# A change to a kernel

A Trainium2 kernel in raw Bass. Each change is traced through the code before it is run; then its result is given, and at the end why.

## The inputs

From the reference program:

~~~python
D_MODEL = 1024
BATCH = 1
SEQ = 256
DEPTH = 2
N_A = DEPTH // 2
N_B = DEPTH - N_A
D_FF = 2816
D_RNN = 1280
N_GATE_BLOCKS = 5
GATE_BW = D_RNN // N_GATE_BLOCKS
CONV_WIDTH = 4
LRU_C = 8.0
N_HEADS = 16
HEAD_DIM = D_MODEL // N_HEADS
DILATION_PAIRS = ((128, 1), (512, 4), (2048, 16))
N_GROUPS = len(DILATION_PAIRS)
DEEPNORM_ALPHA = float((2 * DEPTH) ** 0.25)
DEEPNORM_BETA = float((8 * DEPTH) ** -0.25)
LN_EPS = 1e-5
NEG_INF = -1e30
N_META = 16
CHUNK = 128
PAD = (-N_META) % CHUNK
RET_HEADS = 4
RET_DK = 48
RET_DV = 96
RET_QK = RET_HEADS * RET_DK
RET_W = RET_HEADS * RET_DV
POOL_WINDOWS = (2, 4, 8, 16)
POOL_GROUP = 64
POOL_W = len(POOL_WINDOWS) * POOL_GROUP
FOX_HEADS = 6
FOX_DH = 64
FOX_W = FOX_HEADS * FOX_DH
D_MIX = RET_W + POOL_W + FOX_W
IN_SPLITS = (RET_QK, RET_QK, RET_W, RET_W, POOL_W, FOX_W, FOX_W, FOX_W, FOX_HEADS)
D_IN = sum(IN_SPLITS)
D_FF_2 = -(-8 * D_MODEL // (3 * 256)) * 256
ROPE_BASE = 10000.0
NEG_INF_2 = -1e30
def setup_inputs(seed=0):
    out = dict(first_inputs(seed))
    for name, value in second_inputs(seed + 1).items():
        if name != "x":
            out[name + "_2"] = value
    return out
def setup_inputs(seed=0):
    import zlib
    import numpy as np
    out = dict(_drawn_inputs(seed))
    spreads = {}
    factors = {'rg_conv_b': 5.294,
     'rg_gate_b': 8.0,
     'ln_emb_g_2': 5.212,
     'ln_emb_b_2': 5.05,
     'ret_gn_g_2': 8.0,
     'ln1_g_2': 3.87,
     'ln1_b_2': 3.765,
     'ln2_g_2': 4.111,
     'ln2_b_2': 3.903}
    for name, (base, spread) in spreads.items():
        noise = np.random.default_rng([zlib.crc32(name.encode()), seed]).standard_normal(out[name].shape)
        drawn = base * np.exp(spread * noise) if base else spread * noise
        out[name] = __import__('jax').numpy.asarray(drawn.astype(out[name].dtype))
    for name, factor in factors.items():
        out[name] = (out[name] * factor).astype(out[name].dtype)
    return out
~~~

## The kernel

This version passes the check below. Parts that the changes do not touch are left out, as marked.

~~~python
import numpy as np
import concourse.bass as bass
from concourse import mybir
P = 128
D = 1024
KD = D // P
SEQ = 256
META = 16
TOK = SEQ + META
FF = 2816
KF = FF // P
HALF_F = KF // 2
# ... lines 13 to 20 left out
H_PARTS = ((0, 5), (5, 8), (8, 10))
# ... lines 22 to 29 left out
TOKEN_TILES = (slice(0, P), slice(P, SCORES))
# ... lines 31 to 56 left out
MIX_SLOT = {t: s for s, t in enumerate(MIX_ORDER)}
# ... lines 58 to 83 left out
class Stage:
    def __init__(self, name, chunks, tiles, units):
        self.name, self.chunks, self.tiles, self.units = name, chunks, tiles, units
        self.cols = tiles * P
        self.n0 = self.u0 = 0
def plan():
# ... lines 90 to 95 left out
        s += [Stage(f"mix{l}", WIN_TILES, KD, WIN_TILES), Stage(f"mixo{l}", KD, MIX_K, KD)] + ffn(4 + l)
    n, u = 0, SLOTS
    for st in s:
        st.n0, st.u0 = n, u
        n += st.chunks
        u += st.units
    for a, b in zip(s, s[1:]):
        a.next = b
    s[-1].next = None
    return s
def build(nc, x_in, meta_in, par_in, con_in, bias_in, con2_in, poolw_in, weights, out):
    fp32, fp32r = mybir.dt.float32, mybir.dt.float32r
    ALU, ACT = mybir.AluOpType, mybir.ActivationFunctionType
    AX = mybir.AxisListType
    stages = plan()
    by_name = {st.name: st for st in stages}
    first = -(-nc.sbuf_base // 32) * 32
    slab_bytes = nc.sbuf_usable_end - first - 64
    slab = nc.sbuf_tensor("slab", [P, slab_bytes // 4], fp32)
    slab.__enter__()
    cursor = [first]
    def place(name, free, dtype=fp32):
        t = nc.alloc_sbuf_tensor_at(name, [P, *free], dtype, offset=cursor[0])
        cursor[0] += -(-4 * int(np.prod(free)) // 32) * 32
        assert cursor[0] <= first + slab_bytes, name
        return t
    raw = [place(f"raw{i}", [CHUNK]) for i in range(SLOTS)]
    whi = [place(f"whi{i}", [CHUNK], fp32r) for i in range(SLOTS)]
    wlo = [place(f"wlo{i}", [CHUNK], fp32r) for i in range(SLOTS)]
    x_split = place("x_split", [2, KD, TOK], fp32r)
# ... lines 126 to 134 stand in the diff
    h_hi, h_lo = h_split[:, 0], h_split[:, 1]
    con = place("con", [3 * P])
    ident, ones_d, ones_head = con[:, 0:P], con[:, P:2 * P], con[:, 2 * P:3 * P]
    par = place("par", [N_PAR])
    ab = place("ab", [N_LN * KD])
    eps = place("eps", [1])
    sums = place("sums", [2, TOK])
    msq = place("msq", [3])
    var_t = place("var_t", [3])
    std_t = place("std_t", [3])
    rstd_t = place("rstd_t", [3])
    spare = place("spare", [1])
    frow = place("frow", [2, TOK])
    sgate = place("sgate", [2, TOK])
    prod = place("prod", [2, TOK])
    spc = place("spc", [KR])
    nspc = place("nspc", [KR])
    lser = place("lser", [5, KR])
    mix_at = cursor[0]
    uc = place("uc", [KR, SEQ])
    dec = place("dec", [KR, SEQ])
    tnh = place("tnh", [KR, SEQ])
    ybr = place("ybr", [KR, SEQ])
    cursor[0] = mix_at
    kT = place("kT", [KD, SEQ])
    v_tok = place("v_tok", [2, D])
    qT = place("qT", [2, GROUPS, SEQ])
    dist = place("dist", [GROUPS, SCORES])
    s_even = place("s_even", [2, GROUPS, SCORES])
# ... lines 164 to 169 left out
    cursor[0] = hhi_at + KD * TOK * 4
    s_odd = place("s_odd", [2, GROUPS, SCORES])
    assert cursor[0] <= hlo_at
    s_pair = (s_even, s_odd)
    cursor[0] = mix_at
# ... lines 175 to 180 left out
    cursor[0] = sq_at
    upad = place("upad", [2, CONV - 1 + SEQ])
    a2 = place("a2", [KR // 2, SEQ])
    cursor[0] = sq_at
    small = place("small", [2, 2, SEQ])
    whole = place("whole", [2, 2, SEQ])
    cursor[0] = sq_at
    osb = place("osb", [RET_HEADS, TOK])
    vf_at = cursor[0]
# ... lines 190 to 194 left out
    assert cursor[0] <= hhi_at
    cursor[0] = vf_at
    vr = place("vr", [3, TOK])
    cursor[0] = r_at
# ... lines 199 to 202 left out
    cursor[0] = hhi_at + MIX_K * TOK * 4
# ... lines 204 to 206 left out
    assert cursor[0] <= hlo_at
    cursor[0] = hlo_at + MIX_K * TOK * 4
    c_parts = place("c_parts", [TOK], fp32r)
    rot_in_at = cursor[0]
    rot_in = place("rot_in", [4, TOK])
    rtmp = place("rtmp", [2, TOK])
    rot_at = cursor[0]
    rot = place("rot", [4, TOK])
    assert cursor[0] <= hlo_at + KF * TOK * 4
    cursor[0] = rot_at
    sqh = place("sqh", [RET_HEADS, TOK])
    cursor[0] = rot_in_at
    vr_tok = place("vr_tok", [3, RET_HEADS * RET_DV])
    assert cursor[0] <= rot_at
# ... lines 221 to 223 left out
    def sem(name):
        s = nc.semaphore(name)
        sems.append(s)
        return s.__enter__()
    x_landed = [sem(f"x_landed{i}") for i in range(2)]
    par_landed = sem("par_landed")
    inputs_in = sem("inputs_in")
    zeros = sem("zeros")
    bias_landed = sem("bias_landed")
    con2_landed = sem("con2_landed")
    raw_landed = [sem(f"raw_landed{i}") for i in range(SLOTS)]
    w_hi_done = sem("w_hi_done")
    w_lo_done = sem("w_lo_done")
    chunk_used = sem("chunk_used")
    acc_free = sem("acc_free")
    x_hi_done = sem("x_hi_done")
    x_ready = sem("x_ready")
    ax_done = sem("ax_done")
    gate_done = sem("gate_done")
    small_out = sem("small_out")
    gate_whole = sem("gate_whole")
    up_whole = sem("up_whole")
    prod_done = sem("prod_done")
    half_added = sem("half_added")
    h_hi_done = sem("h_hi_done")
    h_ready = sem("h_ready")
    mean_done = sem("mean_done")
    shift_done = sem("shift_done")
    shifted = sem("shifted")
    ax_shifted = sem("ax_shifted")
# ... lines 254 to 260 stand in the diff
    var_ready = sem("var_ready")
    std_done = sem("std_done")
    rstd_done = sem("rstd_done")
    spread = sem("spread")
    xn_done = sem("xn_done")
    y_done = sem("y_done")
    out_landed = sem("out_landed")
    dve_step = sem("dve_step")
    act_step = sem("act_step")
    ser_e = sem("ser_e")
    spc_done = sem("spc_done")
    u_raw = sem("u_raw")
    pad_zero = sem("pad_zero")
    conv_done = sem("conv_done")
    u_hi_done = sem("u_hi_done")
    u_ready = sem("u_ready")
    tanh_done = sem("tanh_done")
    iu_done = sem("iu_done")
    dec_done = sem("dec_done")
    a2_done = sem("a2_done")
    v_arg = sem("v_arg")
    v_root = sem("v_root")
    gelu_done = sem("gelu_done")
    rg_prod = sem("rg_prod")
    rg_hi = sem("rg_hi")
    rg_ready = sem("rg_ready")
    vT_done = sem("vT_done")
    v_copied = sem("v_copied")
    round_scored = sem("round_scored")
    round_biased = sem("round_biased")
# ... lines 291 to 328 left out
    block = block_guard.__enter__()
# ... lines 330 to 343 left out
    def ahead(st, i, j):
        cols = st.cols
        if isinstance(i, int) and SLOTS * i + j + AHEAD >= st.chunks:
            if st.next is None:
                return None
            cols = st.next.cols
        return *at(st, i, j + AHEAD), cols
    def early_split(st, i, j):
        return (st.name == "o" or st.name.startswith("mixo")) and isinstance(i, int) and SLOTS * i + j < 2
# ... lines 353 to 355 left out
    norm_no = {name: n for n, (name, _, _) in enumerate(norms)}
    version, versions = {"start": 0}, 1
    for name, _, kind in norms:
# ... lines 359 to 361 left out
    tok0 = lambda T: TOK - T
    x_of = {}
    now = "start"
    for st in stages:
        x_of[st.name] = version[now]
        if st.name in norm_no:
            now = st.name if st.name in version else "emb"
    tokens = {st.name: SEQ if st.n0 < by_name["mix0"].n0 or st.n0 > by_name["mix1"].n0 else TOK for st in stages}
    h_at = lambda st: META if st.name == "mixo1" else 0
    token_starts = lambda T: [tok0(T) + min(t * P, T - P) for t in range(-(-T // P))]
    two_banks = lambda s: s % 2
    round_bank = lambda n, e: 2 + 2 * (n % 2) + e
    mix_evicted = lambda st, kind, n: st.u0 + MIX_SLOT[kind, n] + 1
# ... lines 375 to 377 left out
    carry = slice(LOGIT_ROW - HD, LOGIT_ROW - HD + LOGIT_ROWS)
    norm_stages = [x[0] for x in norms if x[0] != "emb"]
    behind_norm = {a.next.name for a in stages if a.name in norm_no and a.next}
    acc = lambda bank, T: ps[:, bank, 0:T]
    two_parts = lambda st: st.name[:-1] in ("in", "out") and tokens[st.name] == SEQ
    part = lambda bank, n: ps[:, bank, SEQ * n:SEQ * (n + 1)]
    halves_added = {f: sum(KD - 1 for g in range(f) if tokens[f"out{g}"] == SEQ) for f in range(6)}
    pairs_apart = {f: sum(KF for g in range(f) if tokens[f"in{g}"] == SEQ) for f in range(6)}
    h_base = [KF * f for f in range(6)]
    @block.sync
    def _(sp):
        def load(st, i, j, first=False):
            n, slot, _ = at(st, i, j)
            if not first:
                sp.wait_ge(w_lo_done, n - SLOTS + 1)
            sp.dma_start(raw[slot][:, 0:st.cols], weights[st.name][SLOTS * i + j]).then_inc(raw_landed[slot], 16)
        for st in stages:
            start = 0
            if st.n0 == 0:
                for j in range(SLOTS):
                    load(st, 0, j, first=True)
                    if j < 2:
                        half = slice(KD // 2 * j, KD // 2 * (j + 1))
                        sp.dma_start(r[:, half, META:TOK], x_in[:, half, :]).then_inc(x_landed[j], 16)
                    if j == 1:
                        sp.dma_start(par[:, :], par_in).then_inc(par_landed, 16)
                sp.dma_start(con[:, :], con_in).then_inc(inputs_in, 16)
                sp.dma_start(r[:, :, 0:META], meta_in).then_inc(inputs_in, 16)
                start = 1
            if st.name == "in1":
                sp.wait_ge(rg_ready, len(H_PARTS))
                sp.dma_start(dist[:, :, :], bias_in).then_inc(bias_landed, 16)
            if st.name == "in3":
                sp.wait_ge(at_ready, PAIRS)
                for j in range(SLOTS):
                    load(st, 0, j)
                    part = slice(N_B * j // SLOTS, N_B * (j + 1) // SLOTS)
                    sp.dma_start(con2[:, part], con2_in[:, part]).then_inc(con2_landed, 16)
                sp.dma_start(poolw[:, :, :, ], poolw_in).then_inc(con2_landed, 16)
                start = 1
            full = st.chunks // SLOTS
            if full - start > 1:
                with sp.Fori(start, full) as i:
                    for j in range(SLOTS):
                        load(st, i, j)
            else:
                full = start
            for s in range(SLOTS * full, st.chunks):
                load(st, s // SLOTS, s % SLOTS)
        for k in range(KD):
            sp.wait_ge(y_done, KD + k + 1)
            sp.dma_start(out[:, k, :], r[:, k, META:TOK]).then_inc(out_landed, 16)
        sp.wait_ge(out_landed, 16 * KD)
    @block.tensor
    def _(pe):
        def products(slot, tile, hi, lo, bank, T, start, stop, rows=P):
            w = slice(tile * P, (tile + 1) * P)
# ... lines 435 to 437 left out
        def wide_products(slot, tile, split, bank, start, stop):
            w = slice(tile * P, (tile + 1) * P)
            nc.tensor.matmul(ps[:, bank, :], whi[slot][:, w], split, start=start, stop=False)
            return nc.tensor.matmul(part(bank, 0), wlo[slot][:, w], split[:, 0], start=False, stop=stop)
        def x_tile(k, T):
            return x_hi[:, k, tok0(T):TOK], x_lo[:, k, tok0(T):TOK]
        def x_products(st, slot, k, bank):
            T = tokens[st.name]
            if two_parts(st):
                return wide_products(slot, k, x_split[:, :, k, tok0(T):TOK], bank, k == 0, k == KD - 1)
            return products(slot, k, *x_tile(k, T), bank, T, k == 0, k == KD - 1)
        def from_x(st, i, j, bank, behind, arriving=False):
            n, slot, _ = at(st, i, j)
# ... lines 451 to 465 left out
        def all_from_x(st, behind):
            pe.wait_ge(acc_free, st.u0)
            if st.n0:
                first_chunks(st)
            else:
                for j in range(FIRST):
                    from_x(st, 0, j, j, st.u0, arriving=True)
# ... lines 473 to 475 left out
        def from_h(st, i, j, tiles, ready=None, begun=None):
            first = isinstance(i, int) and i == 0
            todo = [k for k in range(tiles) if not (begun and first and k in begun[j])]
            if len(todo) == tiles:
                pe.wait_ge(acc_free, SLOTS * i + (st.u0 + j - 3))
                pe.wait_ge(w_lo_done, at(st, i, j)[0] + 1)
            for n, k in enumerate(todo):
                if ready and j == 0 and first:
# ... lines 484 to 487 left out
        def h_products(st, i, j, k, start, stop):
            T = tokens[st.name]
            t = slice(h_at(st), h_at(st) + T)
            rows = RET_DV if st.name.startswith("mixo") and k < RET_HEADS else P
            return products(at(st, i, j)[1], k, h_hi[0:rows, k, t], h_lo[0:rows, k, t], j, T, start, stop, rows)
        def begin(st, j, k, first=0):
            if k == first:
                pe.wait_ge(acc_free, st.u0)
                pe.wait_ge(w_lo_done, st.n0 + j + 1)
            h_products(st, 0, j, k, k == first, False)
        def keep_warm(count):
            for _ in range(count):
                nc.tensor.matmul(acc(7, SEQ), h_hi[:, 0, 0:P], h_hi[:, 0, 0:SEQ], start=True, stop=True)
        def shift(st, i, j):
            if isinstance(i, int) and i == 0 and j == (2 if st.chunks == 2 * KD else 1):
                T = tokens[st.name]
                pe.wait_ge(inputs_in, 32)
                pe.wait_ge(acc_free, st.u0 + 1)
                nc.tensor.matmul(acc(7, T), ones_d, r[:, 0, tok0(T):TOK], start=True, stop=True).then_inc(shift_done, 1)
        def ffn(f):
            st = by_name[f"in{f}"]
            all_from_x(st, lambda i, j: 2 * i + (st.u0 + j // 2 - 1))
            so = by_name[f"out{f}"]
            T = tokens[so.name]
            def half(i, j):
                n, slot, _ = at(so, i, j)
                if j % 2 == 0:
                    pe.wait_ge(acc_free, 2 * i + (so.u0 + j // 2 - 1))
                pe.wait_ge(w_lo_done, n + 1)
                for t in range(HALF_F):
# ... lines 518 to 520 left out
                    if two_parts(so) and not (isinstance(i, int) and 4 * i + j >= so.chunks - 2):
# ... lines 522 to 527 left out
        def layer_norm(name):
            n = norm_no[name]
            T = norms[n][1]
            t = slice(tok0(T), TOK)
            starts = token_starts(T)
            started = []
            def means(tile, first=False, last=False):
                return nc.tensor.matmul(acc(4, T), ones_d, tile[:, t], start=first, stop=last)
            def token_means(tile, col, last=False):
                for m, c in enumerate(starts):
# ... lines 538 to 541 left out
            if name == "emb":
# ... lines 543 to 548 left out
                ins = token_means(sums[:, 1, :], 4, True)
            else:
                pe.wait_ge(sums_done, norm_stages.index(name) + 1)
                means(sums[:, 0, :], first=True)
                token_means(sums[:, 0, :], 0)
                token_means(sums[:, 1, :], 4)
                pe.wait_ge(acc_free, by_name[name].u0 + by_name[name].units)
                means(r[:, KD - 1, :], last=True).then_inc(mean_done, 1)
                token_means(r[:, KD - 1, :], 0)
                pe.wait_ge(sq_done, KD * (n + 1))
                ins = token_means(sq[:, KD - 1, :], 4, True)
            ins.then_inc(stat_done, 1)
            keep_warm(6)
            pe.wait_ge(rstd_done, n + 1)
            for m, c in enumerate(starts):
# ... lines 564 to 567 left out
        def recurrent():
            st, so = by_name["rg"], by_name["rg_out"]
            pe.wait_ge(acc_free, st.u0)
            first_chunks(st)
            dense = [s for s, (kind, _) in enumerate(RG_ORDER) if kind != "gate"]
            for s in range(FIRST, st.chunks):
                kind, b = RG_ORDER[s]
                i, j = s // SLOTS, s % SLOTS
                if kind != "gate":
                    c = dense.index(s)
                    from_x(st, i, j, c % 4, st.u0 + (dense[c - 4] + 1 if c >= 4 else 0))
                    continue
                n, slot, _ = at(st, i, j)
                pe.wait_ge(w_lo_done, n + 1)
                if b:
                    pe.wait_ge(acc_free, st.u0 + RG_ORDER.index(("gate", b - 1)) + 1)
# ... lines 584 to 594 left out
            def ready(k):
                for n, (first, _) in enumerate(H_PARTS):
                    if k == first:
                        pe.wait_ge(rg_ready, n + 1)
            steps(pe, so.chunks, lambda i, j: from_h(so, i, j, KR, ready=ready, begun=(early, early, (), ())))
        def keys_values():
            st = by_name["kv"]
            all_from_x(st, lambda i, j: SLOTS * i + (st.u0 + j - 3))
            pe.wait_ge(acc_free, st.u0 + st.units)
            for t in range(2):
                for m in range(KD):
                    last = nc.tensor.transpose(ps[:, 4 + 2 * t + m // 4, (m % 4) * P:(m % 4 + 1) * P],
                                               sq[:, m, t * P:(t + 1) * P], ident)
            last.then_inc(vT_done, 1)
        def attention():
            st = by_name["q"]
            pe.wait_ge(acc_free, st.u0)
            pe.wait_ge(v_copied, 4)
            def query(s):
                if s == 0:
                    first_chunks(st)
                if s >= FIRST:
                    from_x(st, s // SLOTS, s % SLOTS, two_banks(s), st.u0 + s - 1)
            def scores(n):
                hp, g = n // GROUPS, n % GROUPS
                pe.wait_ge(acc_free, st.u0 + n + 1)
                if n >= 2:
                    pe.wait_ge(round_biased, n - 1)
                for queries, keys in ((slice(0, P), slice(0, P)), (slice(P, SEQ), slice(0, SEQ))):
                    for e in range(2):
                        rows = slice(HD * e, HD * (e + 1))
# ... lines 626 to 649 left out
            so = by_name["o"]
# ... lines 651 to 680 left out
        def hybrid(l):
            st = by_name[f"mix{l}"]
            pe.wait_ge(acc_free, st.u0)
            pe.wait_ge(con2_landed, 16 * (SLOTS + 1))
            f0 = FOX_HEADS * l
            def tile(s):
                if s == 0:
                    first_chunks(st)
                if s >= FIRST:
                    from_x(st, s // SLOTS, s % SLOTS, mix_bank(s), st.u0 + max(0, s - (3 if s < 6 else 1)))
            def token_tiles(t):
                return slice(QT_AT[t], QT_AT[t] + QT[t])
            def fox_scores(pair):
# ... lines 694 to 708 left out
                for q in range(3):
                    for h in heads:
                        rows = slice(HD * (h % 2), HD * (h % 2 + 1))
                        nc.tensor.matmul(out(h, q), qf[rows, pair, token_tiles(q)], kf[rows, pair, 0:FOX_COLS[q]],
                                         start=q != 1, stop=False, skip_group_check=True)
                for q in range(3):
                    for h in heads:
                        rows = slice(HD * (h % 2), HD * (h % 2 + 1))
# ... lines 717 to 757 left out
            def ret_scores():
                pe.wait_ge(rot_done, 4 * (l + 1))
                for k in range(3):
                    for half in range(2):
                        for h in range(RET_HEADS):
                            rows = slice(32 * h, 32 * h + 32)
# ... lines 764 to 768 left out
            def ret_values(h):
# ... lines 770 to 772 left out
                by_values(o, vr_tok, slice(RET_DV * h, RET_DV * (h + 1)), decayed(h)).then_inc(ret_o, 1)
# ... lines 774 to 833 left out
            so = by_name[f"mixo{l}"]
# ... lines 835 to 838 left out
                    pe.wait_ge(pool_ready, 2 * l + k - RET_HEADS + 1)
                else:
                    pe.wait_ge(at_ready, PAIRS + 3 * l + k - (RET_HEADS + 2) + 1)
            for n, k in enumerate(BEGIN_ORDER):
                if n == 2:
                    fox_values(2)
                ready(k)
                for j in range(2):
                    begin(so, j, k, BEGIN_ORDER[0])
            early = BEGIN_ORDER
            steps(pe, so.chunks, lambda i, j: from_h(so, i, j, MIX_K, ready=ready, begun=(early, early, (), ())))
        pe.wait_ge(zeros, 1)
        for _ in range(8):
            nc.tensor.matmul(acc(7, SEQ), sums[:, 0, 0:P], sums[:, 0, 0:SEQ], start=True, stop=True)
        ffn(0)
        layer_norm("out0")
        recurrent()
        layer_norm("rg_out")
        ffn(1)
        layer_norm("out1")
        keys_values()
        ffn(2)
        layer_norm("out2")
        attention()
        layer_norm("o")
        ffn(3)
        layer_norm("out3")
        layer_norm("emb")
        for l in range(LAYERS_2):
            hybrid(l)
# ... lines 869 to 896 stand in the diff
        def link(ins):
            own[0] += 1
            ins.then_inc(act_step, 1)
            act.wait_ge(act_step, own[0])
        def round_chunk(n, slot, rnd, cols, count=1):
            act.wait_ge(raw_landed[slot], 16 * rnd + 16)
            if not isinstance(n, int) or n >= SLOTS:
                act.wait_ge(chunk_used, n - SLOTS + 1)
            nc.scalar.activation(whi[slot][:, 0:cols], raw[slot][:, 0:cols], ACT.Copy).then_inc(w_hi_done, count)
        def next_chunk(st, i, j, count=1):
            a = ahead(st, i, j)
            if a:
                round_chunk(*a, count)
        def round_ahead(st, i, j, count=1):
            if early_split(st, i, j):
                return
            if st.name in behind_norm and isinstance(i, int) and i == 0:
                if j < 2:
                    next_chunk(st, i, j + 2)
                n, t = last_norm
                for k in range((0, 0, 2, 5)[j], (0, 2, 5, KD)[j]):
                    nc.scalar.activation(ax[:, k, t], r[:, k, t], ACT.Identity, scale=ALPHA,
                                         bias=ab[:, KD * n + k:KD * n + k + 1]).then_inc(ax_done, 1)
            else:
                next_chunk(st, i, j, count)
        last_norm = []
        def before_norm(st):
            nc.scalar.activation(spare[:, :], eps[:, :], ACT.Sqrt)
            if st.next:
                round_chunk(*ahead(st.next, 0, 0))
# ... lines 927 to 940 left out
        def ffn(f):
            st = by_name[f"in{f}"]
            T = tokens[st.name]
# ... lines 944 to 946 left out
            def step(i, j):
                round_ahead(st, i, j)
                if f == 0 and isinstance(i, int) and i and j % 2:
                    first_ax(j // 2)
                if two_parts(st):
                    b = j // 2
                    if j == 2 or (j == 0 and not (isinstance(i, int) and i == 0)):
# ... lines 954 to 956 left out
                    if j % 2:
                        act.wait_ge(gate_whole, 2 * i + (pairs_apart[f] + b + 1))
                        nc.scalar.activation(sgate[:, b, 0:T], whole[:, b, 0, :], ACT.Silu).then_inc(gate_done, 1)
                elif j % 2 == 0:
                    act.wait_ge(chunk_used, SLOTS * i + (st.n0 + j + 1))
                    act.wait_ge(acc_free, 2 * i + (st.u0 + j // 2 - 1))
                    nc.scalar.activation(sgate[:, j // 2, 0:T], acc(j, T), ACT.Silu).then_inc(gate_done, 1)
            steps(act, st.chunks, step, start=1)
            if two_parts(st):
                round_product(st.chunks // SLOTS, -1)
            so = by_name[f"out{f}"]
            def out_step(i, j):
                round_ahead(so, i, j)
                if j % 2:
                    if isinstance(i, int) and SLOTS * i + j == so.chunks - 1:
                        before_norm(so)
                    square(so, 2 * i, j // 2)
            steps(act, so.chunks, out_step, start=1)
        def square(st, i, j):
            T = tokens[st.name]
            t = slice(tok0(T), TOK)
            if isinstance(i, int) and i + j == 0:
                return
            if isinstance(i, int) and i + j == 1:
                act.wait_ge(shifted, norm_stages.index(st.name) + 1)
                nc.scalar.activation(sq[:, 0, t], r[:, 0, t], ACT.Square).then_inc(sq_done, 1)
            act.wait_ge(acc_free, i + (st.u0 + j + 1))
            nc.scalar.activation(sq[:, i + j, t], r[:, i + j, t], ACT.Square).then_inc(sq_done, 1)
        def squares(st):
# ... lines 986 to 995 stand in the diff
            n = norm_no[name]
            _, T, kind = norms[n]
            t = slice(tok0(T), TOK)
            nt = len(token_starts(T))
            if name == "emb":
                for k in range(KD):
                    act.wait_ge(xc_done, 4 * n + k // 2 + 1)
                    nc.scalar.activation(sq[:, k, :], r[:, k, :], ACT.Square).then_inc(sq_done, 1)
            act.wait_ge(stat_done, n + 1)
            if name == "emb":
                nc.scalar.activation(std_t[:, 0:nt], ps[:, 5, 4:4 + nt], ACT.Sqrt, bias=eps[:, 0:1]).then_inc(std_done, 1)
            else:
                ns = norm_stages.index(name)
                nc.scalar.activation(msq[:, 0:nt], ps[:, 5, 0:nt], ACT.Square).then_inc(msq_done, 1)
                act.wait_ge(var_ready, ns + 1)
                nc.scalar.activation(std_t[:, 0:nt], var_t[:, 0:nt], ACT.Sqrt, bias=eps[:, 0:1]).then_inc(std_done, 1)
            nxt = None if name == "out3" else by_name["out3" if name == "emb" else name].next
            if nxt:
                round_chunk(*ahead(nxt, 0, 1))
            b = lambda k: par[:, C_B + KD * n + k:C_B + KD * n + k + 1]
            for k in range(KD):
                act.wait_ge(xn_done, KD * n + k + 1)
                if kind == "x":
                    nc.scalar.activation(x_hi[:, k, t], r[:, k, t], ACT.Identity, bias=b(k)).then_inc(x_hi_done, 1)
                else:
                    nc.scalar.activation(r[:, k, t], r[:, k, t], ACT.Identity, bias=b(k)).then_inc(y_done, 1)
            last_norm[:] = n, t
        def recurrent():
            st = by_name["rg"]
# ... lines 1025 to 1038 left out
            def root(half):
                c = slice(5 * half, 5 * half + 5)
                act.wait_ge(v_arg, half + 1)
                nc.scalar.activation(tnh[:, c, :], tnh[:, c, :], ACT.Sqrt).then_inc(v_root, 1)
            def gelu(part):
                first, end = H_PARTS[part]
                act.wait_ge(acc_free, st.u0 + RG_ORDER.index(("y", end - 1)) + 1)
                nc.scalar.activation(ybr[:, first:end, :], ybr[:, first:end, :], ACT.Gelu_apprx_tanh).then_inc(gelu_done, 1)
            def round_result(part):
                first, end = H_PARTS[part]
                act.wait_ge(rg_prod, part + 1)
                nc.scalar.activation(h_hi[:, first:end, 0:SEQ], dec[:, first:end, :], ACT.Copy).then_inc(rg_hi, 1)
            act.wait_ge(pad_zero, 1)
            for s, (kind, m) in enumerate(RG_ORDER):
# ... lines 1053 to 1057 left out
                if s and RG_ORDER[s - 1][0] == "gate":
                    b = RG_ORDER[s - 1][1]
                    act.wait_ge(spc_done, 1)
                    act.wait_ge(acc_free, st.u0 + s)
# ... lines 1062 to 1096 left out
            squares(by_name["rg_out"])
        def keys_values():
            st = by_name["kv"]
            for s in range(2 * KD):
                round_ahead(st, s // SLOTS, s % SLOTS)
                act.wait_ge(chunk_used, st.n0 + s + 1)
                dst = kT[:, s, :] if s < KD else sq[:, s - KD, 0:SEQ]
# ... lines 1104 to 1109 left out
        def attention():
            st = by_name["q"]
# ... lines 1112 to 1118 left out
            def exps(a):
# ... lines 1120 to 1122 left out
                for t, cols in enumerate(TOKEN_TILES):
# ... lines 1124 to 1136 left out
            for s in range(Q_TILES + 7):
# ... lines 1138 to 1149 left out
                if s in (Q_TILES + 3, Q_TILES + 5):
                    next_chunk(by_name["o"], 0, (s - Q_TILES) // 2 - 1)
                if s < Q_TILES:
                    query_tile(s)
            squares(by_name["o"])
        def hybrid(l):
            st = by_name[f"mix{l}"]
            f0 = FOX_HEADS * l
            lr = slice(LOGIT_ROW, LOGIT_ROW + LOGIT_ROWS)
# ... lines 1159 to 1186 left out
            def exps(h):
# ... lines 1188 to 1191 left out
                for q, (c, n, m) in enumerate(zip(FOX_AT, FOX_COLS, QT)):
# ... lines 1193 to 1195 left out
            def copy_transposed(h):
# ... lines 1197 to 1199 left out
                for k in range(3):
                    c = slice(KEY_AT[k], KEY_AT[k] + KEY_COLS[k])
# ... lines 1202 to 1212 left out
            hd = slice(0, RET_DV)
# ... lines 1214 to 1217 left out
            for s in range(WIN_TILES):
# ... lines 1219 to 1223 left out
                if s == 11:
                    for n, h in enumerate(RET_ORDER):
# ... lines 1226 to 1262 left out
            next_chunk(by_name[f"mixo{l}"], 0, 0)
            round_output(2)
            next_chunk(by_name[f"mixo{l}"], 0, 1)
            squares(by_name[f"mixo{l}"])
# ... lines 1267 to 1286 left out
    @block.vector
    def _(dve):
        own = [0]
        def link(ins):
            own[0] += 1
            ins.then_inc(dve_step, 1)
            dve.wait_ge(dve_step, own[0])
        V = nc.vector
        f = lambda ap: ap.bitcast(fp32)
        def rest_of_chunk(n, slot, rnd, cols):
            dve.wait_ge(w_hi_done, n + 1)
            V.tensor_tensor(wlo[slot][:, 0:cols], raw[slot][:, 0:cols], f(whi[slot][:, 0:cols]),
                            ALU.subtract).then_inc(w_lo_done, 1)
        def rest_ahead(st, i, j):
            if early_split(st, i, j):
                return
            if st.name in behind_norm and isinstance(i, int) and i == 0:
# ... lines 1304 to 1306 left out
            a = ahead(st, i, j)
            if a:
                rest_of_chunk(*a)
        def log1p(part, e, s, s2, p):
            if part == 0:
                link(V.tensor_scalar(s, e, 2.0, None, ALU.add))
# ... lines 1313 to 1317 left out
            else:
                for odd in ((15, 13), (11, 9), (7, 5), (3,))[part - 2]:
                    link(V.scalar_tensor_tensor(p, p, 1.0 / odd, s2, ALU.add, ALU.mult))
        def start():
            V.memset(sums[:, :, :], 0.0).then_inc(zeros, 1)
            link(V.memset(eps[:, :], LN_EPS))
            dve.sem_inc(acc_free, SLOTS)
            rest_of_chunk(0, 0, 0, stages[0].cols)
            for k in range(KD):
# ... lines 1327 to 1329 left out
                if k == 1:
                    rest_of_chunk(1, 1, 0, stages[0].cols)
        def parameters(part):
# ... lines 1333 to 1336 left out
            if part == 3:
                link(V.scalar_tensor_tensor(s, p, 1.0, s, ALU.add, ALU.mult))
                link(V.tensor_scalar(s2, par[:, C_LAM:C_LAM + KR], -1.0, 0.0, ALU.mult, ALU.max))
                link(V.scalar_tensor_tensor(s, s, 2.0, s2, ALU.mult, ALU.add))
                link(V.tensor_scalar(nspc[:, :], s, -8.0, None, ALU.mult))
                V.tensor_scalar(spc[:, :], s, 8.0, None, ALU.mult).then_inc(spc_done, 1)
        def ffn(fn):
            st = by_name[f"in{fn}"]
            T = tokens[st.name]
# ... lines 1346 to 1350 left out
            def step(i, j):
                rest_ahead(st, i, j)
                if fn == 0 and isinstance(i, int) and i:
                    parameters(j)
                if two_parts(st):
                    b = j // 2
                    if j == 2 or (j == 0 and not (isinstance(i, int) and i == 0)):
                        rest_of_product(i, b - 1)
                    dve.wait_ge(small_out, SLOTS * i + (2 * pairs_apart[fn] + j + 1))
                    ins = V.tensor_tensor(whole[:, b, j % 2, :], part(j, 0), small[:, b, j % 2, :], ALU.add)
# ... lines 1361 to 1364 left out
                    dve.wait_ge(acc_free, 2 * i + (st.u0 + b + 1))
                    dve.wait_ge(gate_done, 2 * i + (KF * fn + b + 1))
                    V.tensor_tensor(prod[:, b, 0:T], sgate[:, b, 0:T], whole[:, b, 1, :], ALU.mult).then_inc(prod_done, 1)
                elif j % 2:
                    b = j // 2
                    p = 2 * i + b
                    dve.wait_ge(chunk_used, SLOTS * i + (st.n0 + j + 1))
                    dve.wait_ge(gate_done, 2 * i + (KF * fn + b + 1))
                    V.tensor_tensor(prod[:, b, 0:T], sgate[:, b, 0:T], acc(j, T), ALU.mult).then_inc(acc_free, 1)
                    dve.wait_ge(acc_free, 2 * i + (st.u0 + b + 1))
                    V.tensor_copy(h_hi[:, p, 0:T], prod[:, b, 0:T]).then_inc(h_hi_done, 1)
                    dve.wait_ge(h_hi_done, 2 * i + (h0 + b + 1))
                    V.tensor_tensor(h_lo[:, p, 0:T], prod[:, b, 0:T], f(h_hi[:, p, 0:T]),
                                    ALU.subtract).then_inc(h_ready, 1)
            steps(dve, st.chunks, step, start=1)
            if two_parts(st):
                rest_of_product(st.chunks // SLOTS, -1)
            so = by_name[f"out{fn}"]
            def out_step(i, j):
                rest_ahead(so, i, j)
                if j % 2:
                    add_tile(so, 2 * i, j // 2, j // 2, SLOTS * i + (so.n0 + j + 1), 0.5 if fn < 4 else 1.0)
            steps(dve, so.chunks, out_step, start=1)
        def add_tile(st, i, j, bank, chunks_used, scale):
            T = tokens[st.name]
            t = slice(tok0(T), TOK)
            m = i + j
            first = isinstance(i, int) and m == 0
            last = isinstance(i, int) and m == KD - 1
            def less_shift(tile, signal):
                return V.scalar_tensor_tensor(tile, acc(7, T), float(-KD), tile, ALU.mult, ALU.add).then_inc(signal, 1)
            if first:
                dve.wait_ge(ax_done, KD * (x_of[st.name] + 1))
            if isinstance(i, int) and m == 1:
                dve.wait_ge(shift_done, norm_stages.index(st.name) + 1)
                less_shift(r[:, 0, t], shifted)
# ... lines 1401 to 1414 stand in the diff
                add_tile(st, SLOTS * i, j, j, SLOTS * i + (st.n0 + j + 1), 1.0)
            steps(dve, st.chunks, step)
        def layer_norm(name):
            n = norm_no[name]
            _, T, kind = norms[n]
            t = slice(tok0(T), TOK)
            nt = len(token_starts(T))
            def centre(k):
                mean = acc(4, T).unsqueeze(1).broadcast_to([P, 2, T])
                V.tensor_tensor(r[:, k:k + 2, t], r[:, k:k + 2, t], mean, ALU.subtract).then_inc(xc_done, 1)
            dve.wait_ge(mean_done, n + 1)
            if name == "emb":
                for k in range(0, KD, 2):
                    centre(k)
                for k in range(2, KD, 2):
                    dve.wait_ge(sq_done, KD * n + k + 2)
                    link(V.tensor_tensor(sq[:, 0:2, :], sq[:, 0:2, :], sq[:, k:k + 2, :], ALU.add))
                V.tensor_tensor(sums[:, 1, :], sq[:, 0, :], sq[:, 1, :], ALU.add).then_inc(emb_squares, 1)
            else:
                centre(0)
                ns = norm_stages.index(name)
                dve.wait_ge(msq_done, ns + 1)
                V.tensor_tensor(var_t[:, 0:nt], ps[:, 5, 4:4 + nt], msq[:, 0:nt], ALU.subtract).then_inc(var_ready, 1)
            dve.wait_ge(std_done, n + 1)
            V.reciprocal(rstd_t[:, 0:nt], std_t[:, 0:nt]).then_inc(rstd_done, 1)
            if name != "emb":
                centre(2)
                centre(4)
            dve.wait_ge(spread, n + 1)
            dve.wait_ge(xc_done, 4 * n + 3)
            v = version.get(name, 0)
            for k in range(KD + 1):
# ... lines 1447 to 1453 left out
                if k and kind == "x":
                    c = C_B + KD * n + k - 1
                    dve.wait_ge(x_hi_done, KD * v + k)
                    V.scalar_tensor_tensor(x_lo[:, k - 1, t], r[:, k - 1, t], par[:, c:c + 1], f(x_hi[:, k - 1, t]),
                                           ALU.add, ALU.subtract).then_inc(x_ready, 1)
            if name != "out3":
                nxt = by_name["out3" if name == "emb" else name].next
                if nxt:
                    rest_of_chunk(*ahead(nxt, 0, 1))
        def recurrent():
            st = by_name["rg"]
# ... lines 1465 to 1468 left out
            def convolve(m):
                dve.wait_ge(u_raw, m + 1)
                dve.wait_ge(acc_free, st.u0 + RG_ORDER.index(("u", m)) + 1)
                for j in range(CONV - 1):
                    ins = V.scalar_tensor_tensor(uc[:, m, :], upad[:, m % 2, j:j + SEQ],
                                                 par[:, C_CW + j * KR + m:C_CW + j * KR + m + 1], uc[:, m, :], ALU.mult, ALU.add)
# ... lines 1475 to 1477 left out
            def gate_input(b):
                dve.wait_ge(acc_free, st.u0 + RG_ORDER.index(("gate", b)) + 1)
                c = slice(2 * b, 2 * b + 2)
                V.tensor_tensor(uc[:, c, :], uc[:, c, :], ybr[:, c, :], ALU.mult).then_inc(iu_done, 1)
            def root_argument(half):
                c = slice(5 * half, 5 * half + 5)
                dve.wait_ge(a2_done, half + 1)
                V.scalar_tensor_tensor(tnh[:, c, :], a2[:, :, :], 1.0, tnh[:, c, :], ALU.add, ALU.mult).then_inc(v_arg, 1)
            def scan(half):
                c = slice(5 * half, 5 * half + 5)
                dve.wait_ge(v_root, half + 1)
                link(V.tensor_tensor(uc[:, c, :], uc[:, c, :], tnh[:, c, :], ALU.mult))
                for m in range(5 * half, 5 * half + 5):
                    V.tensor_tensor_scan(tnh[:, m, :], dec[:, m, :], uc[:, m, :], 0.0, ALU.mult, ALU.add).then_inc(dve_step, 1)
                    own[0] += 1
            def product(part):
                c = slice(*H_PARTS[part])
                dve.wait_ge(dve_step, own[0])
                dve.wait_ge(gelu_done, part + 1)
                V.tensor_tensor(dec[:, c, :], tnh[:, c, :], ybr[:, c, :], ALU.mult).then_inc(rg_prod, 1)
            def rest_of_result(part):
                first, end = H_PARTS[part]
                dve.wait_ge(rg_hi, part + 1)
                V.tensor_tensor(h_lo[:, first:end, 0:SEQ], dec[:, first:end, :], f(h_hi[:, first:end, 0:SEQ]),
                                ALU.subtract).then_inc(rg_ready, 1)
            for s, (kind, m) in enumerate(RG_ORDER):
                if (kind, m) in RG_VECTOR:
                    n, slot, rnd, cols = ahead(st, s // SLOTS, s % SLOTS)
# ... lines 1506 to 1533 left out
            add_to_ax(by_name["rg_out"])
        def keys_values():
            st = by_name["kv"]
            steps(dve, st.chunks, lambda i, j: rest_ahead(st, i, j), start=1)
        def attention():
            st = by_name["q"]
            def rest(s):
                rest_ahead(st, s // SLOTS, s % SLOTS)
            def bias_max(n):
# ... lines 1543 to 1547 left out
                for e in range(2):
                    for t, cols in enumerate(TOKEN_TILES):
                        ins = V.tensor_tensor_reduce(s_pair[b][:, e, g, cols], ps[:, round_bank(n, e), cols], dist[:, g, cols],
                                                     -head_slope(2 * hp + e), 3e38, ALU.add, ALU.min, nmax_g[:, b, e, t, g:g + 1])
# ... lines 1552 to 1555 left out
            def sum_groups(a):
# ... lines 1557 to 1561 left out
                link(V.tensor_tensor(s[:, e, 1, :], s[:, e, 1, :], s[:, e, 2, :], ALU.add))
                for t, cols in enumerate(TOKEN_TILES):
                    ins = V.tensor_tensor_reduce(s[:, e, 0, cols], s[:, e, 0, cols], s[:, e, 1, cols], rden[:, b, e, t:t + 1], 0.0,
                                                 ALU.add, ALU.add, total[:, b, e, t:t + 1])
# ... lines 1566 to 1570 left out
            for s in range(Q_TILES + 7):
# ... lines 1572 to 1581 left out
                if s in (Q_TILES + 3, Q_TILES + 5):
                    rest_of_chunk(*ahead(by_name["o"], 0, (s - Q_TILES) // 2 - 1))
            add_to_ax(by_name["o"])
        def hybrid(l):
            st = by_name[f"mix{l}"]
            f0 = FOX_HEADS * l
            lr = slice(LOGIT_ROW, LOGIT_ROW + LOGIT_ROWS)
# ... lines 1589 to 1591 left out
            def cumulative_logits(part):
# ... lines 1593 to 1598 left out
                if part == 7:
                    link(V.tensor_copy(c_parts[lr, :], frow[lr, 1, :]))
                    link(V.scalar_tensor_tensor(c_parts[lr, :], f(c_parts[lr, :]), con2[lr, B_LO:B_LO + 1], frow[lr, 1, :],
                                                ALU.mult, ALU.add))
                    V.tensor_copy(c_parts[carry, :], f(c_parts[lr, :])).then_inc(c_done, 1)
                    return
                link(V.scalar_tensor_tensor(s, p, 1.0, s, ALU.add, ALU.mult))
                link(V.tensor_scalar(s2, sgate[lr, 0, :], 0.0, None, ALU.min))
                link(V.scalar_tensor_tensor(s, s, -2.0, s2, ALU.mult, ALU.add))
                link(V.tensor_tensor_scan(frow[lr, 1, :], con2[lr, B_ONE:B_ONE + TOK], s, 0.0, ALU.mult, ALU.add))
            def mask_max(h):
# ... lines 1610 to 1617 left out
                for q, at in enumerate(((bank, 0), (bank, FOX_AT[1]), (bank + 1, 0))):
                    c, n, m = FOX_AT[q], FOX_COLS[q], QT[q]
                    ins = V.tensor_tensor_reduce(s_fox[0:m, h % 3, c:c + n], ps[0:m, at[0], at[1]:at[1] + n],
                                                 con2[0:m, B_MASK + c:B_MASK + c + n], -1.0, 3e38, ALU.add, ALU.min,
# ... lines 1622 to 1624 left out
                dve.sem_inc(nmax_done, 1)
            def normalise(h):
# ... lines 1627 to 1629 left out
                for q, (c, n, m) in enumerate(zip(FOX_AT, FOX_COLS, QT)):
# ... lines 1631 to 1637 left out
            def rotate(which):
# ... lines 1639 to 1641 left out
                for half, (p, q, op) in enumerate(((cos, sin, ALU.subtract), (sin, cos, ALU.add))):
# ... lines 1643 to 1647 left out
            def pool(part):
                dve.wait_ge(acc_free, mix_evicted(st, "pool", 1))
                end = POOL_PAD + TOK
                both = slice(0, 2)
                tok = slice(POOL_PAD, end)
# ... lines 1653 to 1657 left out
                link(V.tensor_tensor(w_a[:, both, 1:end], up[:, both, 1:end], up[:, both, 0:end - 1], ALU.add))
                link(V.tensor_tensor(w_b[:, both, 3:end], w_a[:, both, 3:end], w_a[:, both, 1:end - 2], ALU.add))
                link(V.tensor_tensor(w_a[:, 1, 7:end], w_b[:, 1, 7:end], w_b[:, 1, 3:end - 4], ALU.add))
                link(V.tensor_tensor(w_b[:, 1, 15:end], w_a[:, 1, 15:end], w_a[:, 1, 7:end - 8], ALU.add))
                half = P // 2
                for m in range(2):
                    V.tensor_copy(w_b[0:half, m, tok], w_a[0:half, m, tok]).then_inc(dve_step, 1)
                    own[0] += 1
                dve.wait_ge(dve_step, own[0])
            def decay(h):
# ... lines 1668 to 1670 left out
                for k in range(3):
                    at = slice(KEY_AT[k], KEY_AT[k] + KEY_COLS[k])
# ... lines 1673 to 1675 left out
            hd = slice(0, RET_DV)
            def centre_values():
                dve.wait_ge(vt2_done, 2 * l + 1)
                by_head = lambda tile: tile.rearrange("p (h d) -> p h d", h=RET_HEADS)
                for t in range(3):
                    ins = V.tensor_reduce(v_sum[0:QT[t], t, :], by_head(ps[0:QT[t], 2 + t, 0:FOX_W]), AX.X, ALU.add, negate=True)
                link(ins)
                for t in range(3):
                    n = QT[t]
                    less = v_sum[0:n, t, :].unsqueeze(2).broadcast_to([n, RET_HEADS, RET_DV])
                    ins = V.scalar_tensor_tensor(by_head(vr_tok[0:n, t, :]), less, 1.0 / RET_DV, by_head(ps[0:n, 2 + t, 0:FOX_W]),
                                                 ALU.mult, ALU.add)
# ... lines 1688 to 1772 left out
            rest_of_chunk(*ahead(by_name[f"mixo{l}"], 0, 0))
            rest_of_output(2)
            rest_of_chunk(*ahead(by_name[f"mixo{l}"], 0, 1))
            add_to_ax(by_name[f"mixo{l}"])
# ... lines 1777 to 1801 left out
def constants():
# ... lines 1803 to 1810 left out
    for g, (window, dilation) in enumerate(DILATIONS):
# ... lines 1812 to 1818 left out
    for h in range(FOX_HEADS):
        for row in (LOGIT_ROW, LOGIT_ROW - HD):
            c2[[row + h, row + FOX_HEADS + h], B_SEL + h * P:B_SEL + (h + 1) * P] = -1.0
# ... lines 1822 to 1840 left out
    for n, w in enumerate(POOL_WINDOWS):
        rows = slice(64 * (n % 2), 64 * (n % 2) + 64)
# ... lines 1843 to 1874 left out
def kernel(**inputs):
# ... lines 1876 to 1915 left out
    for l in range(LAYERS_2):
        for n in range(len(POOL_WINDOWS)):
            s = slice(64 * (n % 2), 64 * (n % 2) + 64)
# ... lines 1919 to 1933 left out
~~~

## The check

Each version is built for the chip and then run in the instruction-level simulator with its race detector on. The run must end, and the outputs must be finite and agree with the reference within bounds. A version can fail by a data race, a semaphore race, a deadlock, NaN or inf, wrong values, a read of memory that it has not written, or a refusal by the build. The simulator fills memory that was never written with NaN and refuses most reads of bytes that still belong to an earlier tile.

## Change 1, to the kernel above

~~~diff
--- before.py
+++ after.py
@@ -126,9 +126,9 @@
     x_hi, x_lo = x_split[:, 0], x_split[:, 1]
     ax = place("ax", [KD, TOK])
     r_at = cursor[0]
-    r = place("r", [KD, TOK])
-    sq_at = cursor[0]
-    sq = place("sq", [KD, TOK])
+    r_sq = place("r_sq", [2, KD, TOK])
+    r, sq = r_sq[:, 0], r_sq[:, 1]
+    sq_at = r_at + 4 * KD * TOK
     hhi_at = cursor[0]
     hlo_at = hhi_at + KF * TOK * 4
     h_split = place("h_split", [2, KF, TOK], fp32r)
@@ -254,7 +254,6 @@
     xc_done = sem("xc_done")
     emb_squares = sem("emb_squares")
     sums_done = sem("sums_done")
-    pool_step = sem("pool_step")
     stat_done = sem("stat_done")
     msq_done = sem("msq_done")
     sq_done = sem("sq_done")
@@ -869,28 +868,6 @@
             layer_norm(f"mixo{l}")
             ffn(4 + l)
             layer_norm(f"out{4 + l}")
-    @block.gpsimd
-    def _(pool):
-        own = [0]
-        def add(row, t, a, b):
-            own[0] += 1
-            if own[0] > 2:
-                pool.wait_ge(pool_step, own[0] - 2)
-            nc.gpsimd.tensor_tensor(sums[:, row, t], a, b, ALU.add).then_inc(pool_step, 1)
-        for ns, name in enumerate(norm_stages):
-            st, T = by_name[name], tokens[name]
-            t = slice(tok0(T), TOK)
-            n = norm_no[name]
-            if n:
-                pool.wait_ge(stat_done, n)
-            pool.wait_ge(shifted, ns + 1)
-            for m in range(1, KD - 1):
-                pool.wait_ge(acc_free, st.u0 + m + 1)
-                add(0, t, r[:, 0, t] if m == 1 else sums[:, 0, t], r[:, m, t])
-                pool.wait_ge(sq_done, KD * n + m + 1)
-                add(1, t, sq[:, 0, t] if m == 1 else sums[:, 1, t], sq[:, m, t])
-            pool.wait_ge(pool_step, own[0])
-            pool.sem_inc(sums_done, 1)
     @block.scalar
     def _(act):
         own = [0]
@@ -986,10 +963,10 @@
             def step(i, j):
                 m = SLOTS * i + j
                 round_ahead(st, i, j)
+                if m:
+                    square(st, 0, m - 1)
                 if m == st.chunks - 1:
                     before_norm(st)
-                if m:
-                    square(st, 0, m - 1)
             steps(act, st.chunks, step)
             square(st, 0, st.chunks - 1)
         def layer_norm(name):
@@ -1401,14 +1378,22 @@
             if not first:
                 less_shift(ax[:, m, t], ax_shifted)
                 dve.wait_ge(ax_shifted, i + ((KD - 1) * norm_stages.index(st.name) + j))
-            if last and st.next:
-                rest_of_chunk(*ahead(st.next, 0, 0))
+            if not first and not (isinstance(i, int) and m == 1):
+                dve.wait_ge(sq_done, i + (KD * norm_no[st.name] + j))
+                ins = V.tensor_tensor(sums[:, :, t], sums[:, :, t], r_sq[:, :, i + (j - 1), t], ALU.add)
+                if last:
+                    ins.then_inc(sums_done, 1)
             dve.wait_ge(chunk_used, chunks_used)
             if two_parts(st) and not last:
                 fn = int(st.name[-1])
                 V.scalar_tensor_tensor(ax[:, m, t], part(bank, 1), scale, ax[:, m, t], ALU.mult, ALU.add).then_inc(half_added, 1)
                 dve.wait_ge(half_added, i + (halves_added[fn] + j + 1))
             V.scalar_tensor_tensor(r[:, m, t], acc(bank, T), scale, ax[:, m, t], ALU.mult, ALU.add).then_inc(acc_free, 1)
+            if isinstance(i, int) and m == 1:
+                dve.wait_ge(sq_done, KD * norm_no[st.name] + 1)
+                V.tensor_copy(sums[:, :, t], r_sq[:, :, 0, t])
+            if last and st.next:
+                rest_of_chunk(*ahead(st.next, 0, 0))
         def add_to_ax(st):
             def step(i, j):
                 rest_ahead(st, i, j)
~~~

### Trace

1. The hunks, in order.
 - Placement: `r` and `sq` become views of one tensor `r_sq` of shape [2, KD, TOK], and `sq_at` is computed.
 - Semaphores: `pool_step` goes.
 - GpSimd: the block that built `sums` rows 0 and 1 and incremented `sums_done` goes.
 - ScalarE `squares`: `square(st, 0, m - 1)` now precedes `before_norm`.
 - VectorE `add_tile`: for tiles 2 to 7 it adds `r_sq` tile m-1 into `sums` before the `chunk_used` wait. The last add increments `sums_done`. At m == 1 it copies tile 0 into `sums` after the eviction. `rest_of_chunk` for the next stage moves behind the last eviction.

2. Addresses. One plane is 8 * 272 * 4 = 8704 bytes, which is 272 * 32, so `place` adds no padding. `sq_at = r_at + 4 * KD * TOK` equals the old value, and the cursor after `r_sq` is r_at + 17408, as with two separate tensors. `hhi_at` and all overlays keep their places. `r[:, m, t]` now slices a view, as `h_hi[:, p, 0:T]` already does with a loop-dependent `p`. Every printed use of `r` and `sq` indexes three dimensions. This closes with no growth.

3. Operands. `sums[:, :, t]` is [P, 2, T] and `r_sq[:, :, i + (j - 1), t]` is [P, 2, T], with partitions from dim 0 and the plane step inside the partition row. All are fp32 in SBUF. Both inputs start at partition 0, so the two-input quadrant hazard in the Trainium skill's VectorE page does not arise. The output covers exactly the first input, element on element.

4. Which tiles are summed? At m = 1 the copy puts down tile 0. At m = 2 tile 1 is added, at m = 3 tile 2, and at m = 7 tile 6. PE adds tile 7 itself with `means(r[:, KD - 1, :], last=True)` and `sq[:, KD - 1, :]`. The removed loop `range(1, KD - 1)` also covered tiles 0 to 6 in that order. In an ffn loop body with i = 1, `add_tile(so, 2 * i, ...)` gets 2 and 3, so indices 1 and 2 are read; none is negative. The tests for m == 1 and `last` need a Python integer, and the shift at m == 1 and the old next-chunk call already needed the same.

5. Does VectorE read finished `r` and `sq`? At m, it waits `sq_done` for KD * n + m, which counts squares 0 to m-1. ScalarE issues square m-1 only after `act.wait_ge(acc_free, i + (st.u0 + j + 1))`, that is, after tile m-1 was evicted. That single wait therefore covers VectorE's own earlier write of `r` tile m-1 and the ScalarE write. For the copy at m = 1, square 0 follows `shifted`, which `less_shift(r[:, 0, t], shifted)` increments, so both planes of tile 0 are complete. `emb` contributes its KD squares, and `norm_no` counts it.

6. Same-engine read after write on `sums`. The Trainium skill's VectorE page says the DRAIN does not make this safe, so a wait is needed. The copy at m = 1 has no increment. Is it ordered before the add at m = 2? Between them stand `less_shift(ax[:, m, t], ax_shifted)` and `dve.wait_ge(ax_shifted, i + ((KD - 1) * norm_stages.index(st.name) + j))`. With 7 ax shifts per stage, m = 2 waits for 7 * ns + 2, met only by this shift, issued after the copy. VectorE's engine queue is strict FIFO by the same skill, and its in-order execution puts the copy behind that wait. Tile 3's shift wait likewise follows the tile 2 add, and so on to tile 7. The chain closes at each add.

7. Who else touches `sums`? PE reads it in the layer norm after `sums_done` reaches norm_stages.index + 1. There is one increment per norm stage, on the last add, and earlier adds have been waited for. The removed `pool.wait_ge(stat_done, n)` protected the previous norm's PE reads. Now VectorE first writes `sums` at m = 1 of the next stage, after `dve.wait_ge(std_done, n + 1)` in the previous norm. ScalarE posted `std_done` after `stat_done`, which sits on PE's last statistics matmul. The warm-up reads before `ffn(0)` precede PE's chunk matmuls, which VectorE awaits through `chunk_used` at m = 1 before the copy. `emb` writes row 1 after its own `mean_done`, which follows the `out3` reads. These close.

8. Deadlock in ffn out stages. Tile m is evicted at chunk 2m+1. VectorE at m = 1 waits for square 0. ScalarE issues it at step j = 3 after `round_ahead`, once `shifted` is there, and VectorE posted that before waiting. At m = 7 VectorE needs only square 6, issued at ScalarE's step 13, while `before_norm` and square 7 come at step 15. Square 6 needs only tile 6's eviction. No cycle.

9. Deadlock in `rg_out`, `o` and `mixo`. Here ScalarE runs one step behind: square 0 and square 1 are both issued at step 2. At m = 1 VectorE has evicted tile 1 with an `acc_free` increment and then waits for square 0. ScalarE gets there after `round_ahead(st, 0, 2)`. The value of AHEAD is not printed; `ahead` with `next_chunk(mixo, 0, 0)` and `(0, 1)` covering two skipped steps suggests 2. Rounding chunk 4 then needs its load, freed by chunk 0's `w_lo_done`, and `chunk_used` for chunk 0. An AHEAD of 3 would need chunk 1, whose use VectorE had already awaited. Neither depends on VectorE going past m = 1. At m, VectorE splits chunk m + AHEAD first, then waits for square m-1, which ScalarE issues right after rounding that chunk. This holds to m = 7.

10. Could the next stage's first rounding close a cycle? At m = 7 square 6 is issued before `before_norm`, so VectorE's wait for it does not depend on the next chunk. The moved `rest_of_chunk(*ahead(st.next, 0, 0))` waits `w_hi_done`, which `before_norm` supplies from a raw load whose slot's earlier split is done. PE's layer norm needs `acc_free` and statistics. The order of `w_lo_done` increments is unchanged, since `ahead(nxt, 0, 1)` still follows in `layer_norm`. Closed.

11. Overwrites of what VectorE now reads. `r` tiles are changed next by `centre`, on VectorE itself behind its wait for `mean_done`, which PE posts after its wait for `sums_done`. `sq` and the overlays at `sq_at` are rewritten only beyond the layer norm, which starts after VectorE's last add. `sq` tile 7 is written by ScalarE only after tile 7's eviction, which VectorE issues after the add that reads tile 6, and it is a different tile. Removing `pool_step` leaves no printed wait on it.

12. Forecast. No fault was found. The riskiest new access is the in-place accumulation of `sums` on VectorE, whose instructions before the last carry no semaphore; the `dve.wait_ge(ax_shifted, ...)` in every tile closes it. The second risk is the new wait on `sq_done`, answered by ScalarE's order in `squares`. The version is expected to pass, with the omitted lines as remaining doubt.

Verdict before the run: it passes the check (chance of passing: 88 in 100).

### Result

The version passed the check. It also gave the right result on a Trainium2 chip.

## Why change 1 passed

A near version read memory that it had not written, or went out of bounds:

~~~text
RuntimeError: Attempt to read data for sbuf tensor r_sq_65 (id: 23) accessed memory that's potentially conflicting with
  - r_63 (line 118, 
~~~

From that version to this one:

~~~diff
--- before.py
+++ after.py
@@ -127,9 +127,7 @@
     ax = place("ax", [KD, TOK])
     r_at = cursor[0]
-    r = place("r", [KD, TOK])
-    sq_at = cursor[0]
-    sq = place("sq", [KD, TOK])
-    r_sq = nc.alloc_sbuf_tensor_at("r_sq", [P, 2, KD, TOK], fp32, offset=r_at)
-    assert sq_at == r_at + 4 * KD * TOK
+    r_sq = place("r_sq", [2, KD, TOK])
+    r, sq = r_sq[:, 0], r_sq[:, 1]
+    sq_at = r_at + 4 * KD * TOK
     hhi_at = cursor[0]
     hlo_at = hhi_at + KF * TOK * 4
~~~

The change adds reads that span both planes at once: `V.tensor_copy(sums[:, :, t], r_sq[:, :, 0, t])` and the adds of `r_sq[:, :, i + (j - 1), t]`. The bytes are written as `r` and `sq`. `r_sq = place("r_sq", [2, KD, TOK])` with `r, sq = r_sq[:, 0], r_sq[:, 1]` makes every such write belong to the tensor that the adds read.

The near version placed `r` and `sq` separately and laid `r_sq` over them with `alloc_sbuf_tensor_at(..., offset=r_at)`. Its assert got the address right, yet the simulator refused a read of `r_sq_65` as "potentially conflicting with" `r_63`. The deciding rule comes from the check and the message: bytes belong to the tensor that wrote them, so an equal address is not enough. The message names the tensors but not the reading instruction; likely it is the copy at m == 1, which runs before any of the adds. How the near version behaves on a chip is not run.

The order also holds. The `sq_done` wait for KD * n + m covers squares 0 to m-1, each issued after its tile's eviction. The `ax_shifted` wait stands between successive writes of `sums`. In `squares`, `square` precedes `before_norm`.

The trace in hindsight. The forecast was right. Steps 5 to 9 decided it, and their counts recompute: KD * n + m squares, 7 * ns + 2 shifts at m = 2, tile m evicted at chunk 2m+1. Step 2 checked addresses (8704 bytes per plane, 17408 in all) and indexing of the views, but never asked under which tensor the bytes are written and read; that is the risk the near version met, and step 12 ranked another access first. Step 9 rested on an inferred `AHEAD`, which is not printed, and steps relied on left-out lines of PE's chunk loops; the pass settles the doubt about a deadlock there for this version.

To carry over. When a change reads two neighbouring SBUF tensors through one access pattern, check that the writers use views of that same tensor, since the simulator refuses most reads of bytes last written under another tensor's name, even at an equal address.
